# A change to a kernel

A Trainium2 kernel in Tile. Each change is traced through the code before it is run; then its result is given, and at the end why.

## The inputs

From the reference program:

~~~python
D_MODEL = 1024
BATCH = 1
SEQ = 1024
DEPTH = 1
DEC_BATCH = 8
DEC_SEQ = 8
PAST_LEN = 8192
PAGE_SIZE = 128
D_MIX = D_MODEL
D_CONV = D_MIX // 2
CONV_GROUPS = 8
CONV_W = 31
D_V = D_MIX - D_CONV
GLA_HEADS = 4
D_K = D_V // 2
HEAD_K = D_K // GLA_HEADS
HEAD_V = D_V // GLA_HEADS
GATE_RANK = 16
GATE_NORM = 16.0
CHUNK = 64
EPS = 1e-6
SPLITS_SIZES = (D_CONV, D_CONV, D_CONV, D_K, D_K, D_V, D_V, GATE_RANK)
D_IN = sum(SPLITS_SIZES)
SPLIT_POINTS = tuple(int(s) for s in np.cumsum(SPLITS_SIZES)[:-1])
kernel_name = "hymba_conformer_conv_gla_decoder_step"
_first_inputs = setup_inputs
_narrow_inputs = setup_inputs
_drawn_inputs = setup_inputs
def setup_inputs(seed: int = 0) -> dict:
    key = jax.random.key(seed)
    ks = jax.random.split(key, 20)
    f = jnp.float32
    nrm = lambda k_, shp, s: jax.random.normal(k_, shp, f) * s
    return {
        "x_prompt": nrm(ks[0], (BATCH, SEQ, D_MODEL), 1.0),
        "x_sample": nrm(ks[1], (DEC_BATCH, DEC_SEQ, D_MODEL), 1.0),
        "cache_conv": nrm(ks[2], (DEPTH, DEC_BATCH, CONV_W - 1, D_CONV), 0.5),
        "state_gla": nrm(ks[3], (DEPTH, DEC_BATCH, GLA_HEADS, HEAD_K, HEAD_V), 0.5),
        "norm_g": 1.0 + nrm(ks[4], (DEPTH, D_MODEL), 0.02),
        "w_in": nrm(ks[5], (DEPTH, D_MODEL, D_IN), D_MODEL ** -0.5),
        "w_alpha": nrm(ks[6], (DEPTH, GATE_RANK, D_K), GATE_RANK ** -0.5),
        "b_alpha": nrm(ks[7], (DEPTH, D_K), 0.1),
        "conv_w": nrm(ks[8], (DEPTH, CONV_W, D_CONV), CONV_W ** -0.5),
        "conv_b": nrm(ks[9], (DEPTH, D_CONV), 0.02),
        "cn_g": 1.0 + nrm(ks[10], (DEPTH, D_CONV), 0.02),
        "cn_b": nrm(ks[11], (DEPTH, D_CONV), 0.02),
        "w_pw": nrm(ks[12], (DEPTH, D_CONV, D_CONV), D_CONV ** -0.5),
        "b_pw": nrm(ks[13], (DEPTH, D_CONV), 0.02),
        "gla_g": 1.0 + nrm(ks[14], (DEPTH, HEAD_V), 0.02),
        "w_out": nrm(ks[15], (DEPTH, D_MIX, D_MODEL), D_MIX ** -0.5),
        "final_g": 1.0 + nrm(ks[16], (D_MODEL,), 0.02),
    }
def setup_inputs(seed=0):
    import zlib
    import numpy as np
    out = dict(_first_inputs(seed))
    spreads = {}
    factors = {'conv_b': 5.859, 'cn_g': 8.0, 'cn_b': 8.0, 'b_pw': 7.462, 'gla_g': 7.493, 'final_g': 2.863}
    for name, (base, spread) in spreads.items():
        noise = np.random.default_rng([zlib.crc32(name.encode()), seed]).standard_normal(out[name].shape)
        drawn = base * np.exp(spread * noise) if base else spread * noise
        out[name] = __import__('jax').numpy.asarray(drawn.astype(out[name].dtype))
    for name, factor in factors.items():
        out[name] = (out[name] * factor).astype(out[name].dtype)
    return out
def setup_inputs(seed=0):
    out = dict(_narrow_inputs(seed))
    wider = {'cn_g': 5.33, 'cn_b': 5.04, 'b_pw': 4.15, 'gla_g': 4.18, 'final_g': 3.23}
    for name, times in wider.items():
        mean = out[name].mean()
        out[name] = (mean + times * (out[name] - mean)).astype(out[name].dtype)
    return out
def setup_inputs(seed=0):
    import zlib
    import numpy as np
    out = dict(_drawn_inputs(seed))
    spreads = {}
    factors = {}
    for name, (base, spread) in spreads.items():
        noise = np.random.default_rng([zlib.crc32(name.encode()), seed]).standard_normal(out[name].shape)
        drawn = base * np.exp(spread * noise) if base else spread * noise
        out[name] = __import__('jax').numpy.asarray(drawn.astype(out[name].dtype))
    for name, factor in factors.items():
        out[name] = (out[name] * factor).astype(out[name].dtype)
    return out
~~~

## The kernel

This version passes the check below. Parts that the changes do not touch are left out, as marked.

~~~python
from contextlib import ExitStack
import numpy as np
import concourse.bass as bass
from concourse import mybir
F32 = mybir.dt.float32
F32R = mybir.dt.float32r
U32 = mybir.dt.uint32
AF = mybir.ActivationFunctionType
ALU = mybir.AluOpType
PSUM = bass.MemoryType.PSUM
P = 128
DM = 1024
KT = 8
SEQ = 1024
NB = 8
LB = 8
NTOK = SEQ + NB * LB
NTT = 9
CW = 31
# ... lines 20 to 25 stand in the diff
E_A, E_GL, E_ZC, E_Q, E_K, E_V, E_ZG, E_LR = 0, 512, 1024, 1536, 1792, 2048, 2560, 3072
MT_ORDER = []
for _i in range(4):
    MT_ORDER += [("gl", _i), ("a", _i)]
MT_ORDER += [("q", 0), ("k", 0), ("q", 1), ("k", 1)]
MT_ORDER += [("zc", _i) for _i in range(4)] + [("zg", _i) for _i in range(4)]
MT_COL = {"a": E_A, "gl": E_GL, "zc": E_ZC, "q": E_Q, "k": E_K, "zg": E_ZG}
# ... lines 33 to 72 stand in the diff
        unit = ctx.enter_context(tc.tile_pool(name="unit", bufs=NUNIT))
        wst = ctx.enter_context(tc.tile_pool(name="wst", bufs=2))
        wl = ctx.enter_context(tc.tile_pool(name="wl", bufs=NW))
# ... lines 76 to 93 stand in the diff
        one_h = cst[:, K_1H:K_1H + P]
        one_d = cst[:, K_1D:K_1D + P]
        mask_p = cst[:, K_MP:K_MP + P].bitcast(U32)
        mask_s = cst[0:64, K_MS:K_MS + 64].bitcast(U32)
        def reset(c):
            return cst[:, K_RST:K_RST + 384] if c < 2 else cst[:, K_RST + 384:K_RST + 704]
# ... lines 100 to 115 stand in the diff
        def x_load(c):
# ... lines 117 to 123 stand in the diff
            acc = None
            ms = pt(f"ms{c}")
            if c == 0:
                for k in range(KT):
                    sq = un(f"sq{c}_{k}")
                    act(sq[:, :n], xs[(c, k)][:, :n], AF.Square)
                    mm(ms[:, :n], one_d, sq[:, :n], k == 0, k == KT - 1)
            else:
                for k in range(KT):
                    sq = un(f"sq{c}_{k}")
                    act(sq[:, :n], xs[(c, k)][:, :n], AF.Square)
                    if acc is None:
                        acc = sq
                    else:
                        tt(acc[:, :n], acc[:, :n], sq[:, :n], ALU.add)
                mm(ms[:, :n], one_d, acc[:, :n], True, True)
            rs = un(f"rs{c}")
            act(rs[:, :n], ms[:, :n], AF.Ln, bias=eps)
            act(rs[:, :n], rs[:, :n], AF.Exp, scale=-0.5)
            for k in range(KT):
                xk = xs[(c, k)]
                stt(xk[:, :n], xk[:, :n], pc(C_NG + k), rs[:, :n], ALU.mult, ALU.mult)
# ... lines 146 to 155 stand in the diff
        def wtile(kind, i):
            return [load_split(f"{kind}{i}_{h}", A["w_in"][mt[(kind, i)]][:, 4 * h:4 * h + 4, :], 4, P)
                    for h in range(2)]
        def proj_chunk(name, w, c):
            t0, n = CHUNKS[c]
            ps = pt(f"p_{name}_{c}")
            for k in range(KT):
                hi, lo = w[k // 4]
                r_h, r_l = hh[k][c][:, :n], hl[k][c][:, :n]
                mm(ps[:, :n], hi[:, k % 4, :], r_h, k == 0, False)
                mm(ps[:, :n], hi[:, k % 4, :], r_l, False, False)
                mm(ps[:, :n], lo[:, k % 4, :], r_h, False, k == KT - 1)
            return ps[:, :n]
        cv = {}
        u_p = {}
        conv_ops = []
        def conv_start(ct):
            u, us = u_p[ct], u_s[ct]
            def tap(j):
# ... lines 175 to 194 stand in the diff
            pg = proj_chunk(f"gl{ct}", w, c)
            sig[(ct, c)] = s = un(f"sig{ct}_{c}")
            act(s[:, :n], pg, AF.Sigmoid)
        def a_chunk(ct, w, c):
# ... lines 199 to 216 stand in the diff
        def v_weights(p):
            cols = 272 if p == 0 else 256
            return cols, [load_split(f"v{p}{i}", A[f"wv{p}"][i], 2, cols) for i in range(4)]
        def v_tile(p, w, tk):
            cols, w = w
            rows = P if tk < 8 else 64
            c = min(tk // 3, 2)
            off = tk * P - CHUNKS[c][0]
# ... lines 225 to 231 stand in the diff
                vt[p][8] = v = v_s[p]
            ps = pt(f"pv{p}_{tk}")
            o = ps[:rows, :cols]
            for k in range(KT):
                hi, lo = w[k // 2]
                mm(o, hh[k][c][:, ts_], hi[:, k % 2, :], k == 0, False)
                mm(o, hh[k][c][:, ts_], lo[:, k % 2, :], False, False)
                mm(o, hl[k][c][:, ts_], hi[:, k % 2, :], False, k == KT - 1)
# ... lines 240 to 246 stand in the diff
                for a in range(2):
                    tt(sv[:rows, a, 32:48].bitcast(F32R), src, sv[:rows, a, 0:16], ALU.subtract)
# ... lines 249 to 255 stand in the diff
        gx = {}
        def gates(p, c):
            t0, n = CHUNKS[c]
            pg = pt(f"pg{p}_{c}")
            mm(pg[:, :n], was[:, p * P:(p + 1) * P], lrT[c][:, :n], True, True)
            b = pc(C_BA + p)
# ... lines 262 to 295 stand in the diff
        def q_chunk(p, w, c):
            ep, em, eE, eB, bl = gx[(p, c)]
            n = CHUNKS[c][1]
            ps = proj_chunk(f"q{p}", w, c)
            stt(ep[:, :n], ps, 0.125, ep[:, :n], ALU.mult, ALU.mult)
            stt(eB[:, :n], ps, 0.125, eB[:, :n], ALU.mult, ALU.mult)
        def k_chunk(p, w, c):
            ep, em, eE, eB, bl = gx[(p, c)]
            n = CHUNKS[c][1]
            ps = proj_chunk(f"k{p}", w, c)
            tt(em[:, :n], ps, em[:, :n], ALU.mult)
            tt(eE[:, :n], ps, eE[:, :n], ALU.mult)
        def gla_tile(p, tk):
# ... lines 309 to 311 left out
            qm, km, kd, qd, bl = gx[(p, c)]
            v = vslice(p, tk)
            if tk == 0:
                for j in range(2):
                    o_t[2 * p + j] = bt(f"o{2 * p + j}")
            ph = [pt(f"ph{p}_{tk}_{j}") for j in range(2)]
            for j in range(2):
                r = slice(64 * j, 64 * j + 64)
# ... lines 320 to 329 stand in the diff
                if tk > 0:
                    mm(ph[j][:, P:2 * P], St[p][r, :], qd[r, s], True, False)
                mm(ph[j][:, P:2 * P], v[:, j * P:(j + 1) * P], at[j], tk == 0, True)
            pS = pt(f"pS{p}_{tk}")
# ... lines 334 to 353 stand in the diff
            qm, km, kd, qd, bl = gx[(p, 2)]
            v = v_s[p]
            S0 = S0s[p]
            ph = [pt(f"phs{p}_{j}") for j in range(2)]
            at = [at_s[2 * p + j] for j in range(2)]
            for j in range(2):
# ... lines 360 to 369 stand in the diff
                mm(ph[j][:, P:P + 64], v[:, j * P:(j + 1) * P], at[j], True, False)
                for b in range(NB):
                    mm(ph[j][:, P + b * LB:P + (b + 1) * LB], S0[r, b, :],
# ... lines 373 to 383 stand in the diff
                    r = slice(64 * j, 64 * j + 64)
# ... lines 385 to 392 stand in the diff
        def o_norm(h, c):
            t0, n = CHUNKS[c]
            o = o_t[h][:, t0:t0 + n]
            sq = un(f"osq{h}_{c}")
            act(sq[:, :n], o, AF.Square)
            ps = pt(f"on{h}_{c}")
            mm(ps[:, :n], one_h, sq[:, :n], True, True)
            rstd(sq, ps, n)
            stt(o, o, pc(C_GG), sq[:, :n], ALU.mult, ALU.mult)
        def conv_norm(ct, c):
            t0, n = CHUNKS[c]
            x = cv[ct][:, t0:t0 + n]
            pj = pt(f"pj{c}_{ct}")
            mm(pj[:, :n], Jm, x, True, True)
            sq = un(f"csq{c}_{ct}")
            act(sq[:, :n], pj[:, :n], AF.Square)
            pv = pt(f"pvar{c}_{ct}")
            mm(pv[:, :n], blk, sq[:, :n], True, True)
            rstd(sq, pv, n)
            tt(x, pj[:, :n], sq[:, :n], ALU.mult)
        zc = [None] * 4
        mh, ml = {}, {}
        def zc_chunk(i, w, c):
            t0, n = CHUNKS[c]
            if c == 0:
                zc[i] = bt(f"zc{i}")
            ps = proj_chunk(f"zc{i}", w, c)
            act(zc[i][:, t0:t0 + n], ps, AF.Copy)
        def mix_tiles(e_, c):
            if e_ in MIX_BIG:
                if c == 0:
                    mh[e_], ml[e_] = bt(f"mh{e_}", F32R), bt(f"ml{e_}", F32R)
                t0, n = CHUNKS[c]
                return mh[e_][:, t0:t0 + n], ml[e_][:, t0:t0 + n]
            n = CHUNKS[c][1]
            mh[(e_, c)], ml[(e_, c)] = un(f"mh{e_}_{c}", F32R), un(f"ml{e_}_{c}", F32R)
            return mh[(e_, c)][:, :n], ml[(e_, c)][:, :n]
        def mix(e_, c, ts_):
            t0 = CHUNKS[c][0]
            if e_ in MIX_BIG:
                ss_ = slice(t0 + ts_.start, t0 + ts_.stop)
                return mh[e_][:, ss_], ml[e_][:, ss_]
            return mh[(e_, c)][:, ts_], ml[(e_, c)][:, ts_]
        def zg_chunk(i, w, c):
            t0, n = CHUNKS[c]
            ps = proj_chunk(f"zg{i}", w, c)
            z = un(f"zg{i}_{c}")
            act(z[:, :n], ps, AF.Silu)
# ... lines 441 to 458 stand in the diff
                for c in range(3):
                    gl_chunk(ct, wg, c)
                    conv_tick(3)
                for c in range(3):
                    a_chunk(ct, wa_, c)
                    conv_tick(3)
            else:
                for c in range(3):
# ... lines 467 to 473 stand in the diff
        tt(was[64:128, :], was_f[64:128, 0:256], was_h[64:128, 0:256].bitcast(F32), ALU.subtract)
        fill = []
        def run_fill(n):
            for _ in range(min(n, len(fill))):
                fill.pop(0)()
        wv = v_weights(0)
        wq, wk = None, None
        for tk in range(NTT):
# ... lines 482 to 544 left out
        wpw = [load_split(f"pw{i}", A["w_pw"][i], 4, P) for i in range(4)]
        for c, (t0, n) in enumerate(CHUNKS):
            ch, cl = [], []
            for ct in range(4):
                x = cv[ct][:, t0:t0 + n]
                act(x, x, AF.Silu, bias=pc(C_CBT + ct), scale=pc(C_CG + ct))
                a, b = un(f"ch{c}_{ct}", F32R), un(f"cl{c}_{ct}", F32R)
                split(a[:, :n], b[:, :n], x)
                ch.append(a)
                cl.append(b)
            for e_ in range(4):
                ps = pt(f"pw{c}_{e_}")
                hi, lo = wpw[e_]
                for k in range(4):
                    mm(ps[:, :n], hi[:, k, :], ch[k][:, :n], k == 0, False)
                    mm(ps[:, :n], hi[:, k, :], cl[k][:, :n], False, False)
                    mm(ps[:, :n], lo[:, k, :], ch[k][:, :n], False, k == 3)
                z = zc[e_][:, t0:t0 + n]
                stt(z, ps[:, :n], pc(C_BP + e_), z, ALU.add, ALU.mult)
                hi, lo = mix_tiles(e_, c)
                split(hi, lo, z)
        SPL = [(0, 384), (384, 384), (768, 256)]
# ... lines 567 to 593 stand in the diff
            off = tk * P - CHUNKS[c][0]
            ts_ = slice(off, off + rows)
# ... lines 596 to 605 stand in the diff
                    m_h, m_l = mix(e_, c, ts_)
                    w_h, w_l = wo[(e_, s_)]
                    mm(ps[:rows, :n], m_h, w_h, i == 0, False)
                    mm(ps[:rows, :n], m_h, w_l, False, False)
                    mm(ps[:rows, :n], m_l, w_h, False, i == 7)
                y = xr[s_]
                tt(y, ps[:rows, :n], y, ALU.add)
                act(ps[:rows, :n], y, AF.Square, accum=ss[:rows, s_:s_ + 1])
            tt(ss[:rows, 3:4], ss[:rows, 0:1], ss[:rows, 1:2], ALU.add)
            tt(ss[:rows, 3:4], ss[:rows, 3:4], ss[:rows, 2:3], ALU.add)
            act(ss[:rows, 4:5], ss[:rows, 3:4], AF.Ln, scale=1.0 / DM, bias=eps[:rows])
# ... lines 617 to 623 stand in the diff
    f = {k: np.asarray(v) for k, v in inputs.items()}
    c = np.ascontiguousarray
    x = np.concatenate([f["x_prompt"].reshape(SEQ, DM), f["x_sample"].reshape(NB * LB, DM)], 0)
    w = f["w_in"][0].reshape(KT, P, -1)
    wi = np.stack([w[:, :, MT_COL[k] + P * i:MT_COL[k] + P * i + P].transpose(1, 0, 2) for k, i in MT_ORDER])
    def vcols(p):
        blocks = [w[:, :, E_V + 256 * p:E_V + 256 * p + 256]]
        if p == 0:
            blocks.append(w[:, :, E_LR:E_LR + 16])
        a = np.concatenate(blocks, 2)
        return c(a.reshape(4, 2, P, -1).transpose(0, 2, 1, 3))
    def cols(v):
        return v.reshape(-1, P).T
    par = np.zeros((P, NPAR), np.float32)
    par[:, C_NG:C_NG + 8] = cols(f["norm_g"][0])
    par[:, C_BA:C_BA + 2] = cols(f["b_alpha"][0])
    par[:, C_CW:C_CW + 4 * CW] = f["conv_w"][0].T.reshape(CT, P, CW).transpose(1, 0, 2).reshape(P, CT * CW)
    par[:, C_CB:C_CB + 4] = cols(f["conv_b"][0])
    par[:, C_CG:C_CG + 4] = cols(f["cn_g"][0])
    par[:, C_CBT:C_CBT + 4] = cols(f["cn_b"][0])
    par[:, C_BP:C_BP + 4] = cols(f["b_pw"][0])
    par[:, C_GG:C_GG + 1] = cols(f["gla_g"][0])
    par[:, C_EPS] = EPS
    wa = np.zeros((4, 32, 256), np.float32)
    wa[:, :16] = f["w_alpha"][0][None]
    cst = np.zeros((P, NCST), np.float32)
    i = np.arange(P)
    same = (i[:, None] // 64 == i[None, :] // 64).astype(np.float32) / 64
    cst[:, K_ID:K_ID + P] = np.eye(P)
    cst[:, K_J:K_J + P] = np.eye(P) - same
    cst[:, K_BLK:K_BLK + P] = same
    cst[:, K_1H:K_1H + P] = 1.0 / P
    cst[:, K_1D:K_1D + P] = 1.0 / DM
    cst[:, K_MP:K_MP + P] = i[:, None] <= i[None, :]
    j = np.arange(64)
    cst[:64, K_MS:K_MS + 64] = (j[:, None] <= j[None, :]) & (j[:, None] // LB == j[None, :] // LB)
# ... lines 660 to 664 left out
    bm = (j[:, None] // LB == np.arange(NB)[None]).astype(np.float32)
# ... lines 666 to 682 left out
def kernel(**inputs):
# ... lines 684 to 688 left out
    A = {k: nc.dram_tensor(f"in_{k}", v.shape, mybir.dt.from_np(v.dtype), kind="ExternalInput").ap()
         for k, v in arrays.items()}
    O = {k: nc.dram_tensor(f"out_{k}", s, F32, kind="ExternalOutput").ap() for k, s in _OUTS.items()}
# ... lines 692 to 695 left out
~~~

## The check

Each version is built for the chip and then run in the instruction-level simulator with its race detector on. The run must end, and the outputs must be finite and agree with the reference within bounds. A version can fail by a data race, a semaphore race, a deadlock, NaN or inf, wrong values, a read of memory that it has not written, or a refusal by the build. The simulator fills memory that was never written with NaN and refuses most reads of bytes that still belong to an earlier tile. Tile gives a tile its slot at its first write; tiles of one tag take their slots in the order in which the code first writes them, while other ready work may be reordered; a deadlock over slots is found when the kernel is built.

## Change 1, to the kernel above

~~~diff
--- before.py
+++ after.py
@@ -20,6 +20,7 @@
 CHUNKS = [(0, 384), (384, 384), (768, 320)]
 CT = 4
 EPS = 1e-6
+TC_KW = dict(linearize=True)
 GN = 1.0 / 16.0
 C_NG, C_BA, C_CW, C_CB, C_CG, C_CBT, C_BP, C_GG, C_EPS, NPAR = 0, 8, 10, 134, 138, 142, 146, 150, 151, 152
 K_ID, K_J, K_BLK, K_1H, K_1D, K_MP, K_MS, K_RST, NCST = 0, 128, 256, 384, 512, 640, 768, 832, 832 + 704
@@ -33,40 +34,248 @@
 NBIG, NUNIT, NW = 14, 64, 6
 MIX_BIG = (5, 6, 7)
 WO_BIG = (1, 2, 3)
+class Tile_:
+    def __init__(self, pool, tag, shape, dt, name):
+        self.pool, self.tag, self.shape, self.dt, self.name = pool, tag, list(shape), dt, name
+        self.real, self.acc, self.left, self.first = None, [], 0, None
+    def resolve(self):
+        if self.real is None:
+            self.real = self.pool.tile(self.shape, self.dt, name=self.name, tag=self.tag)
+        return self.real
+class View:
+    def __init__(self, tile, steps, part, idx):
+        self.tile, self.steps, self.part, self.idx = tile, steps, part, idx
+    @staticmethod
+    def of(tile):
+        n = int(np.prod(tile.shape[1:]))
+        return View(tile, (), (0, tile.shape[0]), np.arange(n).reshape(tile.shape[1:]))
+    def __getitem__(self, key):
+        key = key if isinstance(key, tuple) else (key,)
+        p = key[0]
+        part = (self.part[0] + (p.start or 0), self.part[0] + p.stop if p.stop is not None else self.part[1])
+        return View(self.tile, self.steps + (("get", key),), part, self.idx[key[1:]])
+    def bitcast(self, dt):
+        return View(self.tile, self.steps + (("bitcast", dt),), self.part, self.idx)
+    def split(self, t):
+        return View(self.tile, self.steps + (("split", t),), self.part, self.idx.reshape(-1, t))
+    def bcast(self, shape):
+        return View(self.tile, self.steps + (("bcast", list(shape)),), self.part,
+                    np.broadcast_to(self.idx, shape[1:]))
+    @property
+    def n(self):
+        return int(self.idx.size)
+    def region(self):
+        return self.part[0], self.part[1], int(self.idx.min()), int(self.idx.max()) + 1
+    def ap(self):
+        a = self.tile.resolve()
+        for kind, arg in self.steps:
+            if kind == "get":
+                a = a[arg]
+            elif kind == "bitcast":
+                a = a.bitcast(arg)
+            elif kind == "split":
+                a = a.rearrange("p (a t) -> p a t", t=arg)
+            else:
+                a = a.to_broadcast(arg)
+        return a
+class Op:
+    __slots__ = ("eng", "fn", "cost", "table", "prio", "seq", "deps", "users", "wait", "ready", "tiles",
+                 "allocs", "start", "end", "bytes")
+class Program:
+    def __init__(self, slots, reserve):
+        self.ops, self.slots, self.reserve = [], slots, reserve
+        self.low = False
+        self.chain = None
+    def add(self, eng, fn, outs, ins, cost, table=None, nbytes=0):
+        o = Op()
+        o.eng, o.fn, o.cost, o.table, o.bytes = eng, fn, cost, table, nbytes
+        o.seq = len(self.ops)
+        o.prio = o.seq + (1 << 20 if self.low else 0)
+        o.deps, o.users, o.tiles, o.allocs = set(), [], set(), []
+        for views, wr in ((ins, False), (outs, True)):
+            for v in views:
+                if not isinstance(v, View):
+                    continue
+                r = v.region()
+                for (q, w, other) in v.tile.acc:
+                    if (wr or w) and other is not o and q[0] < r[1] and r[0] < q[1] and q[2] < r[3] and r[2] < q[3]:
+                        o.deps.add(other)
+                if wr:
+                    v.tile.acc = [x for x in v.tile.acc
+                                  if not (r[0] <= x[0][0] and x[0][1] <= r[1] and r[2] <= x[0][2] and x[0][3] <= r[3])]
+                v.tile.acc.append((r, wr, o))
+                if v.tile not in o.tiles:
+                    o.tiles.add(v.tile)
+                    v.tile.left += 1
+                if v.tile.first is None:
+                    v.tile.first = o
+                    o.allocs.append(v.tile)
+        if table is not None:
+            if self.chain is not None:
+                o.deps.add(self.chain)
+            self.chain = o
+        self.ops.append(o)
+        return o
+    def schedule(self):
+        import heapq
+        from bisect import bisect_left, insort
+        LAT = {"PE": 200, "DVE": 140, "ACT": 200, "POOL": 150, "SP": 900}
+        IN = {"PE": 150, "DVE": 0, "ACT": 0, "POOL": 0, "SP": 50}
+        free_at = {t: [0.0] * n for t, n in self.slots.items()}
+        pend = {t: [] for t in self.slots}
+        for o in self.ops:
+            o.wait = len(o.deps)
+            o.ready = 0.0
+            for d in o.deps:
+                d.users.append(o)
+            for t in o.allocs:
+                if t.tag in pend:
+                    pend[t.tag].append(o.seq)
+        avail = {e: [] for e in LAT}
+        t_free = {e: 0.0 for e in LAT}
+        events = [(0.0, e) for e in LAT]
+        heapq.heapify(events)
+        for o in self.ops:
+            if o.wait == 0:
+                avail[o.eng].append(o)
+        table = [None]
+        tile_end = {}
+        dma = [0.0, 0.0]
+        done = []
+        def can_alloc(o, t):
+            need = {}
+            for tl in o.allocs:
+                if tl.tag in free_at:
+                    need[tl.tag] = need.get(tl.tag, 0) + 1
+            for tag, n in need.items():
+                have = sum(1 for f in free_at[tag] if f <= t)
+                before = min(bisect_left(pend[tag], o.seq), self.reserve.get(tag, 1 << 30))
+                if have < n + before and not (have >= n and pend[tag][0] == o.seq):
+                    return False
+            return True
+        def cross(d, o):
+            if d.eng == o.eng:
+                return {"PE": 0, "SP": 0}.get(o.eng, 60) if d.eng != "SP" else 900
+            return LAT[d.eng] + IN[o.eng]
+        while events:
+            t, e = heapq.heappop(events)
+            if t < t_free[e]:
+                continue
+            best = None
+            nxt = None
+            for o in avail[e]:
+                if o.ready <= t:
+                    if (best is None or o.prio < best.prio) and can_alloc(o, t):
+                        best = o
+                elif nxt is None or o.ready < nxt:
+                    nxt = o.ready
+            if best is None:
+                if nxt is not None:
+                    heapq.heappush(events, (nxt, e))
+                continue
+            o = best
+            avail[e].remove(o)
+            o.start = t
+            cost = o.cost
+            if o.table is not None and table[0] != o.table:
+                table[0] = o.table
+                cost += 1300
+            if e == "SP":
+                t_free[e] = t + 60
+                dma[0] = max(dma[0], t) + 450
+                dma[1] = max(dma[1], dma[0] + 650) + o.bytes / 360.0
+                o.end = dma[1]
+            else:
+                o.end = t + cost
+                t_free[e] = o.end
+            done.append(o)
+            for tl in o.allocs:
+                if tl.tag in free_at:
+                    k = min(range(len(free_at[tl.tag])), key=lambda i: free_at[tl.tag][i])
+                    free_at[tl.tag][k] = float("inf")
+                    del pend[tl.tag][bisect_left(pend[tl.tag], o.seq)]
+                    for e2 in LAT:
+                        heapq.heappush(events, (max(t, t_free[e2]), e2))
+            for tl in o.tiles:
+                tl.left -= 1
+                tile_end[tl] = max(tile_end.get(tl, 0.0), o.end + LAT[e])
+                if tl.left == 0 and tl.tag in free_at:
+                    k = free_at[tl.tag].index(float("inf"))
+                    free_at[tl.tag][k] = tile_end[tl]
+                    for e2 in LAT:
+                        heapq.heappush(events, (max(tile_end[tl], t_free[e2]), e2))
+            for u in o.users:
+                u.ready = max(u.ready, o.end + cross(o, u))
+                u.wait -= 1
+                if u.wait == 0:
+                    avail[u.eng].append(u)
+                    heapq.heappush(events, (max(u.ready, t_free[u.eng]), u.eng))
+            heapq.heappush(events, (t_free[e], e))
+        if len(done) != len(self.ops):
+            stuck = [(x.seq, x.eng, [a.name for a in x.allocs]) for e in avail for x in avail[e]][:12]
+            raise RuntimeError(f"schedule stuck: {len(done)} of {len(self.ops)}: {stuck}")
+        self.makespan = max(o.end for o in self.ops)
+        return sorted(self.ops, key=lambda o: (o.start, o.seq))
+    def issue(self, preload):
+        table = None
+        for o in self.schedule():
+            if o.table is not None and o.table != table:
+                table = o.table
+                preload(table)
+            o.fn()
 def build(tc, A, O):
     nc = tc.nc
     ctx = ExitStack()
     V, S, G, T = nc.vector, nc.scalar, nc.gpsimd, nc.tensor
-    last_tab = [None]
-    table = [None]
-    order = mybir.DependencyInfo(mybir.DependencyClass.NoSync, mybir.DependencyReason.DATA)
-    def chain(i):
-        if last_tab[0] is not None:
-            tc.add_manual_dep(i.ins, last_tab[0].name, order, reason="table order")
-        last_tab[0] = i.ins
+    prog = Program({"big": NBIG, "unit": NUNIT, "wst": 2, "wl": NW, "wh": NW, "ps": 8, "kT": 2, "S": 3,
+                    "ss": 2, "bl0": 2, "bl1": 2, "bl2": 2},
+                   {"ps": 3, "unit": 6, "big": 2})
     TABLES = {AF.Exp: "natural_log_exp_and_others", AF.Ln: "natural_log_exp_and_others",
               AF.Sigmoid: "sigmoid_and_others", AF.Silu: "silu_and_others"}
+    def R(v):
+        return v.ap() if isinstance(v, View) else v
     def act(out, in_, func, bias=None, scale=None, accum=None):
-        kw = {}
-        if bias is not None:
-            kw["bias"] = bias
-        if scale is not None:
-            kw["scale"] = scale
-        if accum is not None:
-            kw["accum_out"] = accum
-        if func in TABLES and table[0] != TABLES[func]:
-            table[0] = TABLES[func]
-            chain(S.preload_act_table_set(table[0]))
-        i = S.activation(out, in_, func, **kw)
-        if func in TABLES:
-            chain(i)
-        return i
+        def fn():
+            kw = {}
+            if bias is not None:
+                kw["bias"] = R(bias)
+            if scale is not None:
+                kw["scale"] = R(scale)
+            if accum is not None:
+                kw["accum_out"] = R(accum)
+            S.activation(R(out), R(in_), func, **kw)
+        extra = 93 * (isinstance(bias, View) + isinstance(scale, View)) + 90 * (accum is not None)
+        prog.add("ACT", fn, [out, accum], [in_, bias, scale], out.n / 1.2 + 93 + extra, TABLES.get(func))
     def stt(out, a, s, b, op0, op1):
-        return V.scalar_tensor_tensor(out, a, s, b, op0, op1)
+        prog.add("DVE", lambda: V.scalar_tensor_tensor(R(out), R(a), R(s), R(b), op0, op1), [out], [a, s, b],
+                 out.n / 0.96 + 67 + 62 * isinstance(s, View))
     def tt(out, a, b, op):
-        return V.tensor_tensor(out, a, b, op)
+        prog.add("DVE", lambda: V.tensor_tensor(R(out), R(a), R(b), op), [out], [a, b], out.n / 0.96 + 67)
+    def ts(out, a, s1, s2, op0, op1):
+        prog.add("DVE", lambda: V.tensor_scalar(R(out), R(a), R(s1), R(s2), op0, op1), [out], [a, s1, s2],
+                 out.n / 0.96 + 130)
+    def scan(out, a, b):
+        prog.add("DVE", lambda: V.tensor_tensor_scan(R(out), R(a), R(b), 0.0, ALU.mult, ALU.add), [out], [a, b],
+                 out.n / 0.96 + 67)
+    def vcopy(out, a):
+        prog.add("DVE", lambda: V.tensor_copy(R(out), R(a)), [out], [a], out.n / 0.96 + 67)
+    def select(out, m, a):
+        prog.add("DVE", lambda: V.copy_predicated(R(out), R(m), R(a)), [out], [out, m, a], out.n / 0.96 + 67)
+    def zero(out):
+        prog.add("POOL", lambda: G.memset(R(out), 0.0), [out], [], out.n * 1.04 + 40)
+    def dma(out, in_):
+        v = out if isinstance(out, View) else in_
+        prog.add("SP", lambda: nc.sync.dma_start(R(out), R(in_)), [out], [in_], 0,
+                 nbytes=v.n * 4 * (v.part[1] - v.part[0]))
     def mm(ps, lhsT, rhs, start, stop):
-        return T.matmul(ps, lhsT, rhs, start=start, stop=stop, skip_group_check=True)
+        n, m = rhs.n, lhsT.n
+        c = max(n / 2.4 + 2.5, m / 1.2) if R_DT(rhs) else 2 * max(n / 1.2 + 2.5, m / 1.2)
+        prog.add("PE", lambda: T.matmul(R(ps), R(lhsT), R(rhs), start=start, stop=stop, skip_group_check=True),
+                 [ps], [lhsT, rhs], c)
+    def R_DT(v):
+        return v.tile.dt == F32R
+    def transpose(out, in_, idn):
+        prog.add("PE", lambda: T.transpose(R(out), R(in_), R(idn)), [out], [in_, idn], 109)
     with ctx:
         fixed = ctx.enter_context(tc.tile_pool(name="fixed", bufs=1))
         big = ctx.enter_context(tc.tile_pool(name="big", bufs=NBIG))
@@ -76,18 +285,20 @@
         wh = ctx.enter_context(tc.tile_pool(name="wh", bufs=NW))
         sm = ctx.enter_context(tc.tile_pool(name="sm", bufs=2))
         psp = ctx.enter_context(tc.tile_pool(name="psp", bufs=8, space=PSUM))
+        def VT(pool, tag, shape, dt, name):
+            return View.of(Tile_(pool, tag, shape, dt, name))
         def bt(name, dt=F32):
-            return big.tile([P, NTOK], dt, name=name, tag="big")
+            return VT(big, "big", [P, NTOK], dt, name)
         def un(name, dt=F32):
-            return unit.tile([P, 384], dt, name=name, tag="unit")
+            return VT(unit, "unit", [P, 384], dt, name)
         def pt(name):
-            return psp.tile([P, 512], F32, name=name, tag="ps")
+            return VT(psp, "ps", [P, 512], F32, name)
         def split(hi, lo, src):
             act(hi, src, AF.Copy)
             tt(lo, src, hi.bitcast(F32), ALU.subtract)
-        par = fixed.tile([P, NPAR], F32, name="par")
-        cst = fixed.tile([P, NCST], F32, name="cst")
-        was = fixed.tile([P, 256], F32R, name="was")
+        par = VT(fixed, "par", [P, NPAR], F32, "par")
+        cst = VT(fixed, "cst", [P, NCST], F32, "cst")
+        was = VT(fixed, "was", [P, 256], F32R, "was")
         ident = cst[:, K_ID:K_ID + P]
         Jm = cst[:, K_J:K_J + P]
         blk = cst[:, K_BLK:K_BLK + P]
@@ -100,16 +311,16 @@
         def pc(i, n=1):
             return par[:, i:i + n]
         eps = pc(C_EPS)
-        at_p = [fixed.tile([P, P], F32, name=f"at{i}") for i in range(4)]
-        at_s = [fixed.tile([P, 64], F32, name=f"ats{i}") for i in range(4)]
-        lrst = [fixed.tile([P, P], F32, name=f"lrst{i}") for i in range(2)]
-        u_s = [fixed.tile([P, NB, CW - 1 + LB], F32, name=f"us{i}") for i in range(CT)]
-        v_s = [fixed.tile([P, 256], F32, name=f"vs{i}") for i in range(2)]
-        bm = fixed.tile([64, NB], F32, name="bm")
+        at_p = [VT(fixed, f"at{i}", [P, P], F32, f"at{i}") for i in range(4)]
+        at_s = [VT(fixed, f"ats{i}", [P, 64], F32, f"ats{i}") for i in range(4)]
+        lrst = [VT(fixed, f"lrst{i}", [P, P], F32, f"lrst{i}") for i in range(2)]
+        u_s = [VT(fixed, f"us{i}", [P, NB, CW - 1 + LB], F32, f"us{i}") for i in range(CT)]
+        v_s = [VT(fixed, f"vs{i}", [P, 256], F32, f"vs{i}") for i in range(2)]
+        bm = VT(fixed, "bm", [64, NB], F32, "bm")
         for t_ in at_p + at_s + lrst:
-            G.memset(t_, 0.0)
+            zero(t_)
         for t_ in v_s:
-            G.memset(t_[64:128, :], 0.0)
+            zero(t_[64:128, :])
         hh = [[None] * 3 for _ in range(KT)]
         hl = [[None] * 3 for _ in range(KT)]
         xs = {}
@@ -117,7 +328,7 @@
             t0, n = CHUNKS[c]
             for k in range(KT):
                 xk = un(f"x{c}_{k}")
-                nc.sync.dma_start(xk[:, :n], A["xT"][:, k, t0:t0 + n])
+                dma(xk[:, :n], A["xT"][:, k, t0:t0 + n])
                 xs[(c, k)] = xk
         def rms_chunk(c):
             t0, n = CHUNKS[c]
@@ -146,10 +357,10 @@
                 hh[k][c], hl[k][c] = un(f"hh{k}_{c}", F32R), un(f"hl{k}_{c}", F32R)
                 split(hh[k][c][:, :n], hl[k][c][:, :n], xk[:, :n])
         def load_split(name, src, k, m):
-            st = wst.tile([P, k, m], F32, name=f"s_{name}", tag="wst")
-            hi = wh.tile([P, k, m], F32R, name=f"h_{name}", tag="wh")
-            lo = wl.tile([P, k, m], F32R, name=f"l_{name}", tag="wl")
-            nc.sync.dma_start(st, src)
+            st = VT(wst, "wst", [P, k, m], F32, f"s_{name}")
+            hi = VT(wh, "wh", [P, k, m], F32R, f"h_{name}")
+            lo = VT(wl, "wl", [P, k, m], F32R, f"l_{name}")
+            dma(st, src)
             split(hi, lo, st)
             return hi, lo
         mt = {m: i for i, m in enumerate(MT_ORDER)}
@@ -175,20 +386,22 @@
                 if j == 0:
                     cv[ct] = bt(f"cv{ct}")
                 cvt = cv[ct]
-                cs = cvt[:, SEQ:NTOK].rearrange("p (b t) -> p b t", b=NB)
+                cs = cvt[:, SEQ:NTOK].split(LB)
                 w = pc(C_CW + ct * CW + j)
                 if j == 0:
-                    V.tensor_scalar(cvt[:, :SEQ], u[:, 0:SEQ], w, pc(C_CB + ct), ALU.mult, ALU.add)
-                    V.tensor_scalar(cs, us[:, :, 0:LB], w, pc(C_CB + ct), ALU.mult, ALU.add)
+                    ts(cvt[:, :SEQ], u[:, 0:SEQ], w, pc(C_CB + ct), ALU.mult, ALU.add)
+                    ts(cs, us[:, :, 0:LB], w, pc(C_CB + ct), ALU.mult, ALU.add)
                 else:
                     stt(cvt[:, :SEQ], u[:, j:j + SEQ], w, cvt[:, :SEQ], ALU.mult, ALU.add)
                     stt(cs, us[:, :, j:j + LB], w, cs, ALU.mult, ALU.add)
             for j in range(CW):
                 conv_ops.append((tap, j))
         def conv_tick(n):
+            prog.low = True
             for _ in range(min(n, len(conv_ops))):
                 f, j = conv_ops.pop(0)
                 f(j)
+            prog.low = False
         sig = {}
         def gl_chunk(ct, w, c):
             n = CHUNKS[c][1]
@@ -199,18 +412,18 @@
             t0, n = CHUNKS[c]
             us, s = u_s[ct], sig[(ct, c)]
             if c == 0:
-                u_p[ct] = big.tile([P, CW - 1 + SEQ], F32, name=f"u{ct}", tag="big")
-                G.memset(u_p[ct][:, 0:CW - 1], 0.0)
+                u_p[ct] = VT(big, "big", [P, CW - 1 + SEQ], F32, f"u{ct}")
+                zero(u_p[ct][:, 0:CW - 1])
             u = u_p[ct]
             pa = proj_chunk(f"a{ct}", w, c)
             m = min(n, SEQ - t0)
             tt(u[:, CW - 1 + t0:CW - 1 + t0 + m], pa[:, :m], s[:, :m], ALU.mult)
             if m < n:
-                tt(us[:, :, CW - 1:], pa[:, m:n].rearrange("p (b t) -> p b t", b=NB),
-                   s[:, m:n].rearrange("p (b t) -> p b t", b=NB), ALU.mult)
+                tt(us[:, :, CW - 1:], pa[:, m:n].split(LB),
+                   s[:, m:n].split(LB), ALU.mult)
             if c == 2:
-                nc.sync.dma_start(O["conv_p"][:, ct], u[:, SEQ:SEQ + CW - 1])
-                nc.sync.dma_start(O["conv_s"][:, ct], us[:, :, LB:])
+                dma(O["conv_p"][:, ct], u[:, SEQ:SEQ + CW - 1])
+                dma(O["conv_s"][:, ct], us[:, :, LB:])
                 conv_start(ct)
         vt = [[None] * NTT, [None] * NTT]
         lrT = [None] * 3
@@ -225,7 +438,7 @@
             ts_ = slice(off, off + rows)
             if tk < 8:
                 if tk % 4 == 0:
-                    vt[p][tk] = big.tile([P, 4, 256], F32, name=f"v{p}_{tk}", tag="big")
+                    vt[p][tk] = VT(big, "big", [P, 4, 256], F32, f"v{p}_{tk}")
                 vt[p][tk] = v = vt[p][tk - tk % 4] if tk % 4 else vt[p][tk]
                 v = v[:, tk % 4, :]
             else:
@@ -240,7 +453,7 @@
             act(v[:rows], ps[:rows, 0:256], AF.Copy)
             if cols > 256:
                 st = lrst[tk % 2]
-                sv = st.rearrange("p (a b) -> p a b", a=2)
+                sv = st.split(64)
                 src = ps[:rows, 256:272]
                 for a in range(2):
                     act(sv[:rows, a, 0:16].bitcast(F32R), src, AF.Copy)
@@ -249,7 +462,7 @@
                 if off == 0:
                     lrT[c] = un(f"lrT{c}", F32R)
                 tp = pt(f"lrtp{tk}")
-                T.transpose(tp[:, :rows], st[:rows, :], ident[:rows, :rows])
+                transpose(tp[:, :rows], st[:rows, :], ident[:rows, :rows])
                 act(lrT[c][:, ts_], tp[:, :rows], AF.Copy)
         def vslice(p, tk):
             return vt[p][tk][:, tk % 4, :] if tk < 8 else v_s[p]
@@ -262,34 +475,34 @@
             e = un(f"ge{p}_{c}")
             g = un(f"g{p}_{c}")
             act(e[:, :n], pg[:, :n], AF.Abs, bias=b)
-            V.tensor_scalar(g[:, :n], pg[:, :n], b, 0.0, ALU.add, ALU.min)
+            ts(g[:, :n], pg[:, :n], b, 0.0, ALU.add, ALU.min)
             act(e[:, :n], e[:, :n], AF.Exp, scale=-1.0)
             act(e[:, :n], e[:, :n], AF.Ln, bias=1.0)
             tt(g[:, :n], g[:, :n], e[:, :n], ALU.subtract)
             B = un(f"B{p}_{c}")
-            V.tensor_tensor_scan(B[:, :n], reset(c), g[:, :n], 0.0, ALU.mult, ALU.add)
+            scan(B[:, :n], reset(c), g[:, :n])
             D, E = e, g
             np_ = 3 if c < 2 else 2
             m = np_ * P
-            B3 = B[:, :m].rearrange("p (a t) -> p a t", t=P)
-            D3 = D[:, :m].rearrange("p (a t) -> p a t", t=P)
-            E3 = E[:, :m].rearrange("p (a t) -> p a t", t=P)
-            tt(D3, B3, B3[:, :, 63:64].to_broadcast([P, np_, P]), ALU.subtract)
-            tt(E3, B3[:, :, 127:128].to_broadcast([P, np_, P]), B3, ALU.subtract)
+            B3 = B[:, :m].split(P)
+            D3 = D[:, :m].split(P)
+            E3 = E[:, :m].split(P)
+            tt(D3, B3, B3[:, :, 63:64].bcast([P, np_, P]), ALU.subtract)
+            tt(E3, B3[:, :, 127:128].bcast([P, np_, P]), B3, ALU.subtract)
             if c == 2:
-                V.tensor_copy(D[:, m:n], B[:, m:n])
-                Bs = B[:, m:n].rearrange("p (a t) -> p a t", t=LB)
-                Es = E[:, m:n].rearrange("p (a t) -> p a t", t=LB)
-                tt(Es, Bs[:, :, LB - 1:LB].to_broadcast([P, NB, LB]), Bs, ALU.subtract)
+                vcopy(D[:, m:n], B[:, m:n])
+                Bs = B[:, m:n].split(LB)
+                Es = E[:, m:n].split(LB)
+                tt(Es, Bs[:, :, LB - 1:LB].bcast([P, NB, LB]), Bs, ALU.subtract)
             ep = un(f"ep{p}_{c}")
             act(ep[:, :n], D[:, :n], AF.Exp, scale=GN)
             act(B[:, :n], B[:, :n], AF.Exp, scale=GN)
             act(D[:, :n], D[:, :n], AF.Exp, scale=-GN)
             act(E[:, :n], E[:, :n], AF.Exp, scale=GN)
-            bl = sm.tile([P, 12], F32, name=f"bl{p}_{c}", tag=f"bl{c}")
-            S.activation(bl[:, 0:np_], B3[:, :, 127], AF.Copy)
+            bl = VT(sm, f"bl{c}", [P, 12], F32, f"bl{p}_{c}")
+            act(bl[:, 0:np_], B3[:, :, 127], AF.Copy)
             if c == 2:
-                S.activation(bl[:, 4:12], Bs[:, :, LB - 1], AF.Copy)
+                act(bl[:, 4:12], Bs[:, :, LB - 1], AF.Copy)
             gx[(p, c)] = (ep, D, E, B, bl)
         St = [None, None]
         o_t = [None] * 4
@@ -320,10 +533,10 @@
                 mm(ph[j][:, 0:P], km[r, s], qm[r, s], True, True)
             at = [at_p[2 * (tk % 2) + j] for j in range(2)]
             for j in range(2):
-                V.copy_predicated(at[j], mask_p, ph[j][:, 0:P])
+                select(at[j], mask_p, ph[j][:, 0:P])
             pk = pt(f"pk{p}_{tk}")
-            T.transpose(pk[:, 0:P], kd[:, s], ident)
-            kT = sm.tile([P, P], F32, name=f"kT{p}_{tk}", tag="kT")
+            transpose(pk[:, 0:P], kd[:, s], ident)
+            kT = VT(sm, "kT", [P, P], F32, f"kT{p}_{tk}")
             act(kT, pk[:, 0:P], AF.Copy)
             for j in range(2):
                 r = slice(64 * j, 64 * j + 64)
@@ -334,20 +547,20 @@
             for j in range(2):
                 r = slice(64 * j, 64 * j + 64)
                 mm(pS[r, 0:P], kT[:, r], v[:, j * P:(j + 1) * P], True, True)
-            Sn = sm.tile([P, P], F32, name=f"S{p}_{tk}", tag="S")
+            Sn = VT(sm, "S", [P, P], F32, f"S{p}_{tk}")
             if tk == 0:
-                V.tensor_copy(Sn, pS[:, 0:P])
+                vcopy(Sn, pS[:, 0:P])
             else:
                 stt(Sn, St[p], bl[:, tk % 3:tk % 3 + 1], pS[:, 0:P], ALU.mult, ALU.add)
             St[p] = Sn
             for j in range(2):
                 act(o_t[2 * p + j][:, tk * P:(tk + 1) * P], ph[j][:, P:2 * P], AF.Copy)
             if tk == 7:
-                nc.sync.dma_start(O["gla_p"][:, p], Sn)
+                dma(O["gla_p"][:, p], Sn)
         S0s = {}
         def s0_load(p):
-            S0s[p] = big.tile([P, NB, P], F32, name=f"S0_{p}", tag="big")
-            nc.sync.dma_start(S0s[p], A["S0"][:, p])
+            S0s[p] = VT(big, "big", [P, NB, P], F32, f"S0_{p}")
+            dma(S0s[p], A["S0"][:, p])
         def gla_sample(p):
             n0 = 256
             s = slice(n0, n0 + 64)
@@ -360,10 +573,10 @@
                 r = slice(64 * j, 64 * j + 64)
                 mm(ph[j][0:64, 0:64], km[r, s], qm[r, s], True, True)
             for j in range(2):
-                V.copy_predicated(at[j][0:64, :], mask_s, ph[j][0:64, 0:64])
+                select(at[j][0:64, :], mask_s, ph[j][0:64, 0:64])
             pk = pt(f"pks{p}")
-            T.transpose(pk[0:64, 0:P], kd[:, s], ident)
-            kT = sm.tile([64, P], F32, name=f"kTs{p}", tag="kT")
+            transpose(pk[0:64, 0:P], kd[:, s], ident)
+            kT = VT(sm, "kT", [64, P], F32, f"kTs{p}")
             act(kT, pk[0:64, 0:P], AF.Copy)
             for j in range(2):
                 r = slice(64 * j, 64 * j + 64)
@@ -373,11 +586,11 @@
                        qd[r, n0 + b * LB:n0 + (b + 1) * LB], False, True)
             for j in range(2):
                 act(o_t[2 * p + j][:, SEQ:NTOK], ph[j][:, P:P + 64], AF.Copy)
-            kms = big.tile([64, NB, P], F32, name=f"km{p}", tag="big")
-            G.memset(kms, 0.0)
+            kms = VT(big, "big", [64, NB, P], F32, f"km{p}")
+            zero(kms)
             for b in range(NB):
-                V.copy_predicated(kms[:, b, :], bm[:, b:b + 1].bitcast(U32).to_broadcast([64, P]), kT)
-            tt(S0, S0, bl[:, 4:12].rearrange("p (b o) -> p b o", o=1).to_broadcast([P, NB, P]), ALU.mult)
+                select(kms[:, b, :], bm[:, b:b + 1].bitcast(U32).bcast([64, P]), kT)
+            tt(S0, S0, bl[:, 4:12].split(1).bcast([P, NB, P]), ALU.mult)
             for hb in range(2):
                 pS = pt(f"pSs{p}_{hb}")
                 for j in range(2):
@@ -385,8 +598,8 @@
                     for b in range(4):
                         mm(pS[r, b * P:(b + 1) * P], kms[:, hb * 4 + b, r], v[0:64, j * P:(j + 1) * P], True, True)
                 sl = S0[:, hb * 4:(hb + 1) * 4, :]
-                tt(sl, sl, pS.rearrange("p (b d) -> p b d", d=P), ALU.add)
-            nc.sync.dma_start(O["gla_s"][:, p], S0)
+                tt(sl, sl, pS.split(P), ALU.add)
+            dma(O["gla_s"][:, p], S0)
         def rstd(sq, ps, n):
             act(sq[:, :n], ps[:, :n], AF.Ln, bias=eps)
             act(sq[:, :n], sq[:, :n], AF.Exp, scale=-0.5)
@@ -441,18 +654,18 @@
             tt(z[:, :n], o_t[i][:, t0:t0 + n], z[:, :n], ALU.mult)
             hi, lo = mix_tiles(4 + i, c)
             split(hi, lo, z[:, :n])
-        nc.sync.dma_start(par, A["par"])
+        dma(par, A["par"])
         x_load(0)
-        nc.sync.dma_start(cst, A["cst"])
+        dma(cst, A["cst"])
         wg, wa_ = wtile("gl", 0), wtile("a", 0)
         x_load(1)
         rms_chunk(0)
         x_load(2)
         rms_chunk(1)
         rms_chunk(2)
-        nc.sync.dma_start(bm, A["bm"])
+        dma(bm, A["bm"])
         for ct in range(CT):
-            nc.sync.dma_start(u_s[ct][:, :, 0:CW - 1], A["cc"][:, ct])
+            dma(u_s[ct][:, :, 0:CW - 1], A["cc"][:, ct])
         for ct in range(CT):
             if ct > 0:
                 wg, wa_ = wtile("gl", ct), wtile("a", ct)
@@ -467,7 +680,7 @@
                     gl_chunk(ct, wg, c)
                     a_chunk(ct, wa_, c)
         was_f = un("was_f")
-        nc.sync.dma_start(was_f[:, 0:256], A["wa"])
+        dma(was_f[:, 0:256], A["wa"])
         was_h = un("was_h", F32R)
         act(was_h[:, 0:256], was_f[:, 0:256], AF.Copy)
         act(was[0:64, :], was_f[0:64, 0:256], AF.Copy)
@@ -567,27 +780,27 @@
         wo = {}
         def wo_load(e_):
             if e_ in WO_BIG:
-                hi = big.tile([P, DM], F32R, name=f"woh{e_}", tag="big")
-                lo = big.tile([P, DM], F32R, name=f"wol{e_}", tag="big")
+                hi = VT(big, "big", [P, DM], F32R, f"woh{e_}")
+                lo = VT(big, "big", [P, DM], F32R, f"wol{e_}")
                 for h in range(2):
                     hs = slice(512 * h, 512 * h + 512)
-                    st = wst.tile([P, 512], F32, name=f"s_wo{e_}_{h}", tag="wst")
-                    nc.sync.dma_start(st, A["w_out"][e_][:, hs])
+                    st = VT(wst, "wst", [P, 512], F32, f"s_wo{e_}_{h}")
+                    dma(st, A["w_out"][e_][:, hs])
                     split(hi[:, hs], lo[:, hs], st)
                 for s_, (c0, n) in enumerate(SPL):
                     wo[(e_, s_)] = hi[:, c0:c0 + n], lo[:, c0:c0 + n]
             else:
                 for s_, (c0, n) in enumerate(SPL):
-                    st = wst.tile([P, 384], F32, name=f"s_wo{e_}_{s_}", tag="wst")
-                    nc.sync.dma_start(st[:, :n], A["w_out"][e_][:, c0:c0 + n])
+                    st = VT(wst, "wst", [P, 384], F32, f"s_wo{e_}_{s_}")
+                    dma(st[:, :n], A["w_out"][e_][:, c0:c0 + n])
                     hi, lo = un(f"woh{e_}_{s_}", F32R), un(f"wol{e_}_{s_}", F32R)
                     split(hi[:, :n], lo[:, :n], st[:, :n])
                     wo[(e_, s_)] = hi[:, :n], lo[:, :n]
         E_ORDER = [4, 5, 6, 7, 0, 1, 2, 3]
         for e_ in E_ORDER:
             wo_load(e_)
-        fg = big.tile([P, DM], F32, name="fg", tag="big")
-        nc.sync.dma_start(fg, A["fg"])
+        fg = VT(big, "big", [P, DM], F32, "fg")
+        dma(fg, A["fg"])
         for tk in range(NTT):
             rows = P if tk < 8 else 64
             c = min(tk // 3, 2)
@@ -596,10 +809,10 @@
             tr = slice(tk * P, tk * P + rows)
             xr = []
             for s_, (c0, n) in enumerate(SPL):
-                xt_ = (wh, wl)[tk % 2].tile([P, 384], F32, name=f"xr{tk}_{s_}", tag=("wh", "wl")[tk % 2])
-                nc.sync.dma_start(xt_[:rows, :n], A["x"][tr, c0:c0 + n])
+                xt_ = VT((wh, wl)[tk % 2], ("wh", "wl")[tk % 2], [P, 384], F32, f"xr{tk}_{s_}")
+                dma(xt_[:rows, :n], A["x"][tr, c0:c0 + n])
                 xr.append(xt_[:rows, :n])
-            ss = sm.tile([P, 6], F32, name=f"ss{tk}", tag="ss")
+            ss = VT(sm, "ss", [P, 6], F32, f"ss{tk}")
             for s_, (c0, n) in enumerate(SPL):
                 ps = pt(f"py{tk}_{s_}")
                 for i, e_ in enumerate(E_ORDER):
@@ -617,7 +830,9 @@
             act(ss[:rows, 4:5], ss[:rows, 4:5], AF.Exp, scale=-0.5)
             for s_, (c0, n) in enumerate(SPL):
                 stt(xr[s_], xr[s_], ss[:rows, 4:5], fg[:rows, c0:c0 + n], ALU.mult, ALU.mult)
-                nc.sync.dma_start(O["y"][tr, c0:c0 + n], xr[s_])
+                dma(O["y"][tr, c0:c0 + n], xr[s_])
+        with tc.manual_schedule():
+            prog.issue(S.preload_act_table_set)
 _OUTS = {"y": (NTOK, DM), "conv_p": (P, CT, CW - 1), "conv_s": (P, CT, NB, CW - 1),
          "gla_p": (P, 2, P), "gla_s": (P, 2, NB, P)}
 def prep(inputs):
~~~

### Trace

1. Hunks in order.
   - `TC_KW = dict(linearize=True)` is added.
   - `Tile_`, `View`, `Op` and `Program` are added: every operation is recorded, list-scheduled and issued later.
   - `act`, `stt`, `tt`, `mm` become recorders; `ts`, `scan`, `vcopy`, `select`, `zero`, `dma`, `transpose` join them. The manual table-order edges go.
   - All pools' tiles become `VT(...)`: tags "big" (14), "unit" (64), "wst" (2), "wl"/"wh" (6), "ps" (8), "kT", "S", "ss", "bl0..2".
   - Rearranges become `.split`, broadcasts `.bcast`.
   - `conv_tick` marks its operations low priority.
   - The tail calls `prog.issue(...)` under `tc.manual_schedule()`.

2. View arithmetic. `cvt[:, SEQ:NTOK].split(LB)` covers 64 columns as 8 by 8, as with `b=NB`. `st.split(64)` on 128 columns gives a=2. `bl[:, 4:12].split(1).bcast([P, NB, P])` turns (8,1) into (8,128). `bm[:, b:b+1]...bcast([64, P])` turns (1,) into (128,). `B3[:, :, 127]` indexes `idx[(slice, 127)]`, which numpy accepts. `eps[:rows]` produces a one-element tuple key. All shapes agree, and operand engines are unchanged.

3. Does the recorder lose a dependency? `region()` is a bounding box, and a write drops accesses lying inside its box. The write itself depends on each conflicting one, and anything later overlapping a dropped box overlaps the new box too, so order stays transitive. For `us`, the DMA box is [0,296) and the product's box is [30,304): they overlap, so the dependency exists. A reader that follows a read needs no edge. Closed by `(wr or w) and other is not o`.

4. Issue order: `sorted(..., key=(o.start, o.seq))`. A user's `ready` is at least its producer's `end`, and every end exceeds its start (`dma[1]` grows by at least 650). A producer is always issued earlier.

5. Tables. `o.deps.add(self.chain)` keeps table functions in recorded order, and `issue` calls `preload` at each change. The Trainium skill says cheap functions such as copy, relu and abs sit in every set, so Copy and Abs between loads are no concern provided issue order holds on ScalarE.

6. PSUM bits in `gla_tile`. Scores use `mm(ph[j][:, 0:P], ..., True, True)`; then `mm(ph[j][:, P:2 * P], St[p]..., True, False)`, then the `v` matmul with start `tk == 0`. Columns 0:128 and 128:256 are disjoint boxes, so the state matmul has no edge to the scores. The `v` matmul does follow the scores, through `at`. If the state matmul is issued first, the scores' start flag clears the bits of the whole 2 KiB bank, as the skill's PSUM page states, and the `v` matmul overwrites instead of adding. The state matmul needs `qd` and `St`; the scores need `km`, which `k_chunk` makes later, and also a PSUM slot. The scores have the lower `seq`, so they win when both are ready. This fault is possible, not certain. `gla_sample` is safe: its start matmul reads `at[j]`, which follows the scores.

7. Slot table against pools. `"S": 3` is given to the model, while `sm` is `tile_pool(name="sm", bufs=2)` and `Sn = VT(sm, "S", [P, P], ...)` resolves with no other count. Model 3, real 2. Other tags: kT 2, ss 2, bl 2, wst 2, wl/wh `NW`, ps 8, big and unit agree.
   Can the third slot be used? S(k) is read by the state matmuls and by the `stt` of tile k+1. `stt` of tile k+2 starts a third tile and needs S(k+1), pS(k+2) and `bl` only. With pS(k+2) done early, S(k) ends at 0, `stt` k+1 runs 60 to about 322, and `stt` k+2 starts near 382. The two state matmuls of tile k+1 start at 290 and, at the earliest, near 508. So the second would be issued after the write that needs S(k)'s slot. This requires PE to have run a tile ahead; the driver order (lines 482 to 544) is left out.

8. Who charges a slot? `v.tile.first = o; o.allocs.append(v.tile)` binds the allocation to the first recorded toucher only. `can_alloc` looks only at `o.allocs`. Is a sibling that writes a disjoint part forced behind that first toucher? Apart from the chain of table functions, dependencies come from overlapping boxes only, so it is not. The sibling may be issued while the first waits for a slot, and `resolve()` then creates the real tile there.

9. Places where that can happen:
   - `wo_load`, e_ = 1: `hi` is first touched by the split of columns 0:512; the split of 512:1024 writes a disjoint box, with its own staging tile (wst has 2). When "big" is full, half 0 fails `can_alloc` while half 1 has an empty "big" need and passes.
   - `zc[i]`: chunk 0 charges, chunks 1 and 2 do not.
   - `vt`: block 0 of 4 charges, blocks 1 to 3 do not.
   - `cv`: the `cvt[:, :SEQ]` tap charges, the `cs` tap does not.

   In each case the real pool would be asked for a fifteenth tile.

10. Is "big" ever full? Late live tiles include cv 4, zc 4, and mh/ml for `MIX_BIG` 6: that is 14 of `NBIG` 14 if they all overlap. In addition `fg` is a DMA with no dependency; `reserve` for big is 2, so it is admitted once three slots are free, which holds near time 0. It then stays until the last `stt`. S0 tiles and the `zero(u...)` and `zero(kms)` memsets are likewise admitted early. Effective capacity is therefore about 13, and pressure is strong exactly when the `w_out` halves arrive.

11. Trip by hand: 14 slots are held, including `fg`. Half 0 of `woh1` is blocked; its staging tile stays. Half 1's DMA lands in the second staging slot, and its `act` is ready with nothing to charge, so ScalarE takes it. At issue the fifteenth big tile is first written before the remaining accesses of the 14 holders are issued. With each engine's issue order fixed, no release can precede it if every holder still has an access that stands behind it on its engine or depends on what does. That is a slot cycle, which the build finds.

12. Does the model correct itself? Half 0 later charges its slot, and `tl.left` falls correctly; nothing moves the early write. If the model instead ran dry it would raise `schedule stuck`, also over slots.

13. Remaining places. Never-written reads: `at` is zeroed before `select`, which lists `out` among its inputs, so the memset comes first. Upper halves of `v_s` and the columns of `lrst` follow the same rule. DRAM outputs are disjoint. No line shown here uses `TC_KW`.

14. Weighing. The slot model departs from the real pools in two ways: `"S": 3` against 2, and siblings that write without charging. Both lead to a tile whose slot is freed only by later-issued instructions. The bank-clearing reorder of step 6 would give wrong values but would be met after the build. None is certain without the computed schedule, but full "big" slots make the second likely. The forecast is a slot deadlock at build, with a pass the main alternative.

Verdict before the run: it deadlocks (chance of passing: 40 in 100).

### Result

The version deadlocked.

~~~text
DeadlockException: Deadlock detected!
Tile s_wo4_0_3838 (needed by I-3839, InstDMACopy from kernel.py::268) is waiting for a slot of tag 'wst' of pool 'wst' (bufs=2); all of that tag's slots are held by s_pw2_3735, s_pw3_3753.
Tile ml6_3823 (needed by I-3824, InstTensorTensor from kernel.py::253) is waiting for a slot of tag 'big' of pool 'big' (bufs=14); all of that tag's slots are held by cv0_653, cv1_1184, cv2_2034, cv3_2876, fg_181, mh5_3680, mh6_3784, ml5_3686, o2_2598, o3_2668, zc0_2892, zc1_3123, zc2_3278, zc3_3414.
If the tiles on a line above must be live at the same time, raise bufs= for their tag or give some of them another tag.
  line 907, in kernel: with _tile.TileContext(nc) as tc:
~~~

## Trying a fix

Step 8 found this fault; step 9 missed its place. `ml6_3823` is that uncharged sibling: its first write, I-3824, finds 14 holders, `fg_181` and `o2_2598` among them. `s_wo4_0_3838` is a second, later wait. Each toucher must follow `first`; step 7's `"S": 3` becomes 2 as well.

~~~diff
--- before.py
+++ after.py
@@ -111,4 +111,6 @@
                     v.tile.first = o
                     o.allocs.append(v.tile)
+                elif v.tile.first is not o:
+                    o.deps.add(v.tile.first)
         if table is not None:
             if self.chain is not None:
@@ -228,5 +230,5 @@
     ctx = ExitStack()
     V, S, G, T = nc.vector, nc.scalar, nc.gpsimd, nc.tensor
-    prog = Program({"big": NBIG, "unit": NUNIT, "wst": 2, "wl": NW, "wh": NW, "ps": 8, "kT": 2, "S": 3,
+    prog = Program({"big": NBIG, "unit": NUNIT, "wst": 2, "wl": NW, "wh": NW, "ps": 8, "kT": 2, "S": 2,
                     "ss": 2, "bl0": 2, "bl1": 2, "bl2": 2},
                    {"ps": 3, "unit": 6, "big": 2})
~~~

No sibling can now be issued before the operation that pays for its slot, and the edges only point back in recorded order. The scores also precede the state matmul in `ph`, closing step 6. The risk is `schedule stuck`, because `fg` keeps a slot: `ml6` must wait for `o2`, and `ml7` for the `cv` or `zc` tiles. Those releases need neither tile, so a pass is likelier than not. Chance of passing: 77 in 100.

The patched version passed the check.

The pass bears out step 8's reading at build; the patched version was not run on a chip. The patch cures the fault, but a disjoint sibling now waits for the first toucher even with slots free. `"S": 2` and step 6's edge went untested alone. "Each toucher must follow `first`" is too strong: charging the earliest would do. "`ml6` must wait for `o2`" is false: any freed "big" slot serves.

## Why change 1 failed

The deciding rule comes from the code and the message: where each engine's issue order is fixed, a tile's first write may not find all `bufs` slots of its tag held by tiles whose remaining accesses stand behind it on its engine or depend on what does, so a slot model has to charge the operation that really writes a tile first. In the starting kernel Tile gave out the slots itself, and tiles of one tag were first written in the order of the code.

On a chip. The build stops while the instructions are being ordered, so no program exists and nothing reaches a chip.

The trace in hindsight. Step 8 decided it, with step 10's full "big" and early `fg`, both borne out by the message. Step 10's "exactly when the `w_out` halves arrive" is false: "big" was already full when `ml6` was to be first written, with `o2` and `o3` still held. Step 11's example was the wrong tile: it blocks half 0 of `woh1`, while the message names `ml6`; of the `w_out` loads only `s_wo4_0`, a staging tile whose splits go to unit tiles, is named.

Step 9's list omits `mix_tiles`, and its "In each case the real pool would be asked for a fifteenth tile" holds only when 14 are held. Step 4's "`dma[1]` grows by at least 650" is false: on a backlog it grows by `o.bytes / 360.0`; the end still exceeds the start by at least 1100.

Step 7's 3 against 2 is real but not in the message, and its reach rested on left-out driver order; the patched version sets it to 2. Step 6's bank-clearing order was not tested by the failing version, whose build stopped first. The patched version rules it out, since the state matmul now depends on the scores, the first toucher of `ph[j]`.

To carry over. When a change adds a scheduler that models tile slots, check that every operation able to touch a tile first is charged for its slot or ordered behind the one that is, including writers of disjoint parts, and that no modelled slot count exceeds the pool's `bufs`.
